# A change to a kernel

A Trainium2 kernel in Tile. Each change is traced through the code before it is run; then its result is given, and at the end why.

## The inputs

From the reference program:

~~~python
D_MODEL = 1024
BATCH = 1
SEQ = 1024
DEPTH = 1
DIFF_HEADS = 4
DIFF_HEAD_DIM = 64
DIFF_VAL_DIM = 2 * DIFF_HEAD_DIM
RET_HEADS = 4
RET_KEY_DIM = 64
RET_VAL_DIM = 128
D_FF = 256 * ((8 * D_MODEL // 3 + 255) // 256)
CONV_WIDTH = 3
Q_BLOCK = 128
RET_CHUNK = 128
NORM_EPS = 1e-6
SUBLN_EPS = 1e-5
SPLIT_SIZES = (
    DIFF_HEADS * DIFF_HEAD_DIM,
    DIFF_HEADS * DIFF_HEAD_DIM,
    DIFF_HEADS * DIFF_HEAD_DIM,
    DIFF_HEADS * DIFF_HEAD_DIM,
    DIFF_HEADS * DIFF_VAL_DIM,
    RET_HEADS * RET_KEY_DIM,
    RET_HEADS * RET_KEY_DIM,
    RET_HEADS * RET_VAL_DIM,
    RET_HEADS * RET_VAL_DIM,
    D_MODEL,
    D_MODEL,
)
D_IN = sum(SPLIT_SIZES)
kernel_name = 'hybrid_diffattn_retention_convffn'
_drawn_inputs = setup_inputs
def setup_inputs(seed: int = 0) -> dict:
    key = jax.random.key(seed)
    ks = jax.random.split(key, 20)
    L, D, F = DEPTH, D_MODEL, D_FF
    nrm = lambda k, shape, fan: jax.random.normal(k, shape, jnp.float32) * (fan ** -0.5)
    gain = lambda k, shape: 1.0 + 0.02 * jax.random.normal(k, shape, jnp.float32)
    return {
        'x': jax.random.normal(ks[0], (BATCH, SEQ, D), jnp.float32),
        'g_mix': gain(ks[1], (L, D)),
        'w_in': nrm(ks[2], (L, D, D_IN), D),
        'lam_q1': 0.1 * jax.random.normal(ks[3], (L, DIFF_HEAD_DIM), jnp.float32),
        'lam_k1': 0.1 * jax.random.normal(ks[4], (L, DIFF_HEAD_DIM), jnp.float32),
        'lam_q2': 0.1 * jax.random.normal(ks[5], (L, DIFF_HEAD_DIM), jnp.float32),
        'lam_k2': 0.1 * jax.random.normal(ks[6], (L, DIFF_HEAD_DIM), jnp.float32),
        'g_diff_sub': gain(ks[7], (L, DIFF_VAL_DIM)),
        'w_diff_proj': nrm(ks[8], (L, DIFF_HEADS * DIFF_VAL_DIM, D), DIFF_HEADS * DIFF_VAL_DIM),
        'w_ret_proj': nrm(ks[9], (L, RET_HEADS * RET_VAL_DIM, D), RET_HEADS * RET_VAL_DIM),
        'w_out': nrm(ks[10], (L, D, D), D),
        'g_ffn': gain(ks[11], (L, D)),
        'w_up': nrm(ks[12], (L, D, 2 * F), D),
        'conv_w': nrm(ks[13], (L, CONV_WIDTH, 2 * F), CONV_WIDTH),
        'conv_b': 0.01 * jax.random.normal(ks[14], (L, 2 * F), jnp.float32),
        'w_down': nrm(ks[15], (L, F, D), F),
        'g_final': gain(ks[16], (D,)),
    }
def setup_inputs(seed=0):
    import zlib
    import numpy as np
    out = dict(_drawn_inputs(seed))
    spreads = {}
    factors = {'lam_q1': 4.679,
     'lam_k1': 3.392,
     'lam_q2': 8.0,
     'g_diff_sub': 6.256,
     'g_ffn': 4.07,
     'conv_b': 8.0,
     'g_final': 2.861}
    for name, (base, spread) in spreads.items():
        noise = np.random.default_rng([zlib.crc32(name.encode()), seed]).standard_normal(out[name].shape)
        drawn = base * np.exp(spread * noise) if base else spread * noise
        out[name] = __import__('jax').numpy.asarray(drawn.astype(out[name].dtype))
    for name, factor in factors.items():
        out[name] = (out[name] * factor).astype(out[name].dtype)
    return out
~~~

## The kernel

This version passes the check below. Parts that the changes do not touch are left out, as marked.

~~~python
import math
from contextlib import ExitStack
from functools import partial
import numpy as np
import concourse.bass as bass
import concourse.tile as tile
from concourse import mybir
from concourse._compat import with_exitstack
F32 = mybir.dt.float32
F32R = mybir.dt.float32r
AF = mybir.ActivationFunctionType
ALU = mybir.AluOpType
PSUM = bass.MemoryType.PSUM
P = 128
S = 1024
D = 1024
NST = S // P
KB = D // P
NH = 4
HD = 64
DV = 128
# ... lines 22 to 28 left out
GAMMAS = (1.0 - 2.0 ** (-5.0 - np.arange(NH, dtype=np.float32))).astype(np.float32)
LOG_G = np.log(GAMMAS).astype(np.float32)
SLOPES = [2.0 ** (-8.0 * (h + 1.0) / NH) for h in range(NH)]
# ... lines 32 to 35 left out
PAR_GAIN = PAR_SUB + 1
PAR_N = PAR_GAIN + 3 * KB
C_ID = 0
C_DT = C_ID + P
# ... lines 40 to 42 left out
C_N = C_ONE + P
# ... lines 44 to 54 left out
def _weights(w_in, w_diff, w_ret, w_out, w_up, w_down):
    units = {}
    out = []
    def add(name, block):
# ... lines 59 to 75 left out
    blocks = [np.arange(j * P, (j + 1) * P) for j in range(KB)]
# ... lines 77 to 111 left out
def hybrid_block(ctx: ExitStack, tc: tile.TileContext, units, xT, wall, lams, pars, consts, dist, out):
    nc = tc.nc
    one = ctx.enter_context(tc.tile_pool(name="one", bufs=1))
    tp = ctx.enter_context(tc.tile_pool(name="tp", bufs=2))
    dram = ctx.enter_context(tc.tile_pool(name="dram", bufs=1, space=bass.MemoryType.DRAM))
    small = ctx.enter_context(tc.tile_pool(name="small", bufs=4))
    def t4(tag, name, dt=F32, shape=(P, 1024)):
        return tp.tile(list(shape), dt, tag=tag, name=name, bufs=BUFS[tag])
    cst = one.tile([P, C_N], F32, name="cst")
    par = one.tile([P, PAR_N], F32, name="par")
    nc.sync.dma_start(out=par, in_=pars)
    ident = cst[:, C_ID : C_ID + P]
# ... lines 124 to 128 left out
    def gain(i, k):
        at = PAR_GAIN + i * KB + k
        return par[:, at : at + 1]
    def split(src, hi, lo, engine=nc.vector):
        nc.scalar.activation(hi, src, AF.Copy)
        engine.tensor_tensor(lo, src, hi.bitcast(F32), op=ALU.subtract)
    class Queue:
        last = None
        def load(self, out, in_):
            with tc.issue_after(self.last):
                inst = nc.sync.dma_start(out=out, in_=in_)
            self.last = inst.ins
        def load_unit(self, out, name):
            at, width = units[name]
            self.load(out, wall[at : at + P * width].rearrange("(p c) -> p c", p=P))
    queue = Queue()
    table = one.tile([P, 1], F32, name="table")
    def weight(name, tag=None, engine=nc.vector, parts=1):
        n = "_".join(map(str, name))
        at, width = units[name]
        raw = t4("wraw", f"raw_{n}")
        if isinstance(tag, list):
            hi, lo = tag
        elif tag:
            hi, lo = (t4(tag, f"{a}_{n}", F32R) for a in ("hi", "lo"))
        else:
            hi, lo = (t4(f"w{a}", f"{a}_{n}", F32R) for a in ("hi", "lo"))
        block = wall[at : at + P * width].rearrange("(p c) -> p c", p=P)
        for i in range(parts):
            cs = slice(i * width // parts, (i + 1) * width // parts)
            queue.last = nc.sync.dma_start(out=raw[:, cs], in_=block[:, cs]).ins
            split(raw[:, cs], hi[:, cs], lo[:, cs], engine)
        return hi, lo
# ... lines 162 to 168 left out
    def channel_major(ps, w, act, n, c):
        cs = slice(c * 512, (c + 1) * 512)
        product(ps, [(tuple(t[:, k * P : (k + 1) * P] for t in w), tuple(t[:, cs] for t in act(k))) for k in range(n)])
# ... lines 172 to 174 left out
    class Squares:
        def __init__(self, ssum, cs, name, defer=False):
# ... lines 177 to 182 left out
        def add(self, src):
# ... lines 184 to 190 left out
            self.waiting.append((sq, nc.vector if self.defer or self.n == KB else nc.gpsimd))
# ... lines 192 to 211 left out
    first_half, second_half = slice(0, 512), slice(512, S)
    def part(ps, ws, acts, start, stop, cols=slice(0, 512)):
        n = 3 * len(ws)
        i = 0
        for (w, at), a in zip(ws, acts):
            for x, y in ((0, 0), (0, 1), (1, 0)):
                nc.tensor.matmul(
                    ps[:, cols], w[:, x * 512 + at : x * 512 + at + P], a[y][:, cols],
                    start=start and i == 0, stop=stop and i == n - 1, skip_group_check=True,
                )
                i += 1
    HK = KB // 2
    def sub(out, a, b, engine=nc.vector):
        engine.tensor_tensor(out, a, b, op=ALU.subtract)
    def plus(out, a, b, engine=nc.vector):
        engine.tensor_tensor(out, a, b, op=ALU.add)
    def copy(out, a):
        nc.scalar.activation(out, a, AF.Copy)
    class Form:
# ... lines 231 to 235 left out
        def hi(self):
# ... lines 237 to 239 left out
        def lo(self, engine=nc.vector):
            sub(self.t[:, 512:], self.x, self.t[:, 0:512].bitcast(F32), engine)
    n_forms = [0]
    def weight_form(src, name):
        n_forms[0] += 1
        return Form(("whi", "wlo")[n_forms[0] % 2], src, name)
    class Step:
        def __init__(self, label, mm, load=(), sums=(), forms=(), post=()):
            self.label, self.mm, self.load, self.sums, self.forms = label, mm, list(load), list(sums), list(forms)
            self.first, self.pre, self.post = [], [], list(post)
    LOAD, SUMS, HI, LO = 9, 4, 3, 2
    steps, index, behind = [], {}, []
    def step(label, *args, **kwargs):
        index[label] = len(steps)
        steps.append(Step(label, *args, **kwargs))
# ... lines 255 to 258 left out
    def issue(first=-LOAD, end=None):
        n = len(steps)
        for i in range(first, n if end is None else end):
            for ahead, ops in (
                (0, lambda s: s.first), (LOAD, lambda s: s.load), (SUMS, lambda s: s.sums), (HI, lambda s: [f.hi for f in s.forms]),
                (LO, lambda s: [f.lo for f in s.forms]), (0, lambda s: s.pre + [s.mm] + s.post),
            ):
                if 0 <= i + ahead < n:
                    for op in ops(steps[i + ahead]):
                        op()
    def manual():
        return tc.manual_schedule(engines={getattr(mybir.EngineType, n) for n in ("PE", "DVE", "Activation", "Pool")})
    with ExitStack() as first:
        pp = first.enter_context(tc.tile_pool(name="pp", bufs=2, space=PSUM))
        turn = [0]
        def psum(tags, name):
            turn[0] += 1
            return pp.tile([P, 512], F32, tag=tags[turn[0] % len(tags)], name=name)
# ... lines 277 to 282 left out
        for k in range(KB):
            xt = t4("s", f"x{k}")
            tag = "br" if k < 4 else "c" if k < 6 else "vo" if k < 7 else "s"
            hi, lo = (t4(tag, f"u{e}{k}", F32R) for e in range(2))
# ... lines 287 to 308 left out
        for st in range(NST):
            to_va(st, 0, first_ps[st])
        rst_x = [sq.rstd(psum("r", f"tiny_x{c}")) for c, sq in enumerate(squares)]
        rows = [across(rst_x[c], psum("r", f"row_x{c}"), f"x{c}") for c in range(2)]
        wv = [weight(("va", 1, i)) for i in range(2)]
        for st in range(NST):
# ... lines 315 to 330 left out
        for k in range(KB):
            xt = t4("s", f"xn{k}")
            nc.sync.dma_start(out=xt, in_=xT[k * P : (k + 1) * P, :])
            for c in range(2):
                cs = slice(c * 512, (c + 1) * 512)
                normalize(xt[:, cs], xt[:, cs], k, cs, 0, rows[c], hT, (nc.vector, nc.gpsimd)[c])
        for h in range(NH):
            for c in range(2):
                v = va[h][:, 4 * c : 4 * c + 4, :]
                r = rst_x[c].rearrange("p (a b) -> p a b", b=1)
                nc.gpsimd.tensor_tensor(v, v, r.broadcast_to([P, 4, DV]), op=ALU.mult)
        lam_in = t4("at", "lam_in", shape=(P, 2, 2, HD))
# ... lines 343 to 345 left out
        nlam = one.tile([P, 1], F32, name="nlam")
        lsum = one.tile([P, 2], F32, name="lsum")
        lprod = t4("at", "lprod", shape=(P, 2, HD))
        nc.vector.tensor_tensor(lprod, lam_in[:, :, 0, :], lam_in[:, :, 1, :], op=ALU.mult)
        nc.vector.tensor_reduce(lsum, lprod, axis=mybir.AxisListType.X, op=ALU.add)
        nc.scalar.activation(lsum, lsum, AF.Exp)
        nc.vector.tensor_tensor(nlam, lsum[:, 1:2], lsum[:, 0:1], op=ALU.subtract)
        nc.vector.tensor_scalar(nlam, nlam, -LAM_INIT, None, op0=ALU.add)
        def gemm(name, tags, nm, done, engine=nc.vector):
            w = weight(name, engine=engine)
            for c in range(2):
                ps = psum(tags, f"ps{nm}_{c}")
                channel_major(ps, w, of_h, KB, c)
                done(slice(c * 512, (c + 1) * 512), ps)
        oa = []
        ssq_a = one.tile([P, NST * NH], F32, name="ssq_a")
        low, top = slice(0, HD), slice(HD, P)
        def queries_keys(h):
            sc = -(HD**-0.5) / SLOPES[h]
            qs = [t4("br", f"q{m}_{h}", F32R) for m in range(2)]
            tag = "c" if h % 2 else "br"
            ks = [[t4(tag, f"k{e}{m}_{h}", F32R) for e in range(2)] for m in range(2)]
            def queries(cs, ps):
                for q, a, b in ((qs[0], low, top), (qs[1], top, low)):
                    nc.scalar.activation(q[a, cs], ps[a], AF.Copy, scale=sc)
                    nc.vector.scalar_tensor_tensor(
                        q[b, cs], ps[a], sc, q[a, cs].bitcast(F32), op0=ALU.mult, op1=ALU.subtract
                    )
            def keys(cs, ps):
                for (kh, kl), a in zip(ks, (low, top)):
                    for b in (low, top):
                        nc.scalar.activation(kh[b, cs], ps[a], AF.Copy)
                    for b in (low, top):
                        nc.vector.tensor_tensor(kl[b, cs], ps[a], kh[a, cs].bitcast(F32), op=ALU.subtract)
# ... lines 380 to 382 left out
        def attention(h, qs, ks, blocks=(3, 7, 6, 5, 4, 2, 1, 0)):
            if len(oa) == h:
                oa.append(t4("vo", f"oa{h}", shape=(P, NST, DV)))
            for i in blocks:
                width = (i + 1) * P
                row = small.tile([P, 9], F32, tag="row", name=f"row{h}_{i}")
                z, rz, mn, ratio = row[:, 0:2], row[:, 2:4], row[:, 4:8], row[:, 8:9]
                ss = []
                for m in range(2):
                    s = t4("s", f"s{h}_{i}_{m}")
                    low_ = 3e38
                    for c in range(0, width, 512):
                        n = min(512, width - c)
                        ps = psum("x", f"pss{h}_{i}_{m}_{c}")
                        for e, k in enumerate(ks[m]):
                            nc.tensor.matmul(
                                ps[:, : max(n, 256)], qs[m][:, i * P : (i + 1) * P], k[:, c : c + max(n, 256)],
                                start=e == 0, stop=e == 1,
                            )
                        at = mn[:, 2 * m + (c > 0) : 2 * m + (c > 0) + 1]
                        nc.vector.tensor_tensor_reduce(
                            s[:, c : c + n], ps[:, :n], dst_t[:, S - width + c : S - width + c + n], SLOPES[h], low_,
                            op0=ALU.add, op1=ALU.min, accum_out=at,
                        )
                        low_ = at
                    nc.scalar.activation(s[:, :width], s[:, :width], AF.Exp, bias=low_, scale=-1.0, accum_out=z[:, m : m + 1])
                    ss.append(s)
                nc.vector.reciprocal(rz, z)
                nc.vector.scalar_tensor_tensor(ratio, z[:, 0:1], rz[:, 1:2], nlam, op0=ALU.mult, op1=ALU.mult)
                nc.vector.scalar_tensor_tensor(
                    ss[0][:, :width], ss[1][:, :width], ratio, ss[0][:, :width], op0=ALU.mult, op1=ALU.add
                )
                po = psum("r", f"po{h}_{i}")[:, 0:DV]
                for k0 in range(0, i + 1, 4):
                    n = min(4, i + 1 - k0)
                    pt = psum("b", f"pat{h}_{i}_{k0}")
                    for k in range(n):
                        nc.tensor.transpose(pt[:, k * P : (k + 1) * P], ss[0][:, (k0 + k) * P : (k0 + k + 1) * P], ident)
                    at = t4("at", f"at{h}_{i}_{k0}", shape=(P, 512))
                    nc.scalar.activation(at[:, : n * P], pt[:, : n * P], AF.Copy)
                    for k in range(n):
                        kb = k0 + k
                        nc.tensor.matmul(po, at[:, k * P : (k + 1) * P], va[h][:, kb, :], start=kb == 0, stop=kb == i)
                od = oa[h][:, i, :]
                nc.vector.tensor_scalar(od, po, rz[:, 0:1], None, op0=ALU.mult)
                jk = t4("kd", f"jk{h}_{i}", shape=(P, DV))
                nc.scalar.activation(jk, od, AF.Square, accum_out=ssq_a[:, h * NST + i : h * NST + i + 1])
# ... lines 430 to 441 stand in the diff
            gemm((name, p), "g", f"{name}{p}", lambda cs, ps: copy(t[:, cs], ps), nc.gpsimd)
            spill(name, p, t)
        t_saved = []
        def h_sums():
            for k in range(HK):
                a, b = t4("vo", f"ta{k}"), t4("br", f"tb{k}")
                for t, e in ((a, k), (b, k + HK)):
                    plus(t, hT[0][e].bitcast(F32), hT[1][e].bitcast(F32))
                b11, b12, b21, b22 = a[:, 0:512], a[:, 512:], b[:, 0:512], b[:, 512:]
                sub(b11, b12, b11)
                sub(b12, b22, b12)
                sub(b22, b22, b11)
                sub(b21, b21, b22)
                t_saved.append([dram.tile([P, S], F32, name=f"t_saved{e}_{k}") for e in range(2)])
                for t, d in zip((a, b), t_saved[k]):
                    nc.sync.dma_start(out=d, in_=t)
        h_sides = {(p, k): [t[k + q][:, cs] for t in hT] for p, q, cs in ((1, 0, first_half), (2, HK, first_half), (3, HK, second_half)) for k in range(HK)}
        def h_side(p, k, tag=None):
            if tag:
                t = t4(tag, f"ht{p}_{k}", F32R)
                hi, lo = t[:, 0:512], t[:, 512:]
            else:
                hi, lo = (t[k][:, second_half] for t in hT)
            e, cs = {5: (0, first_half), 7: (0, second_half), 4: (1, first_half), 6: (1, second_half)}[p]
            nc.sync.dma_start(out=lo.bitcast(F32), in_=t_saved[k][e][:, cs])
            split(lo.bitcast(F32), hi, lo)
            h_sides[p, k] = hi, lo
        class Pair:
            def __init__(self, i, name, e, func, done):
                self.i, self.names, self.func, self.done = i, ((name, e), (name, e + 1)), func, done
                self.label = f"{name}{e}"
                self.tags = ("wraw", "wraw") if i % 2 == 0 else ("vo", "g")
            def load(self, q):
                t = t4(self.tags[q], f"raw{q}_{self.label}")
                queue.load_unit(t, self.names[q])
                if q == 0:
                    self.a11, self.a12 = t[:, 0:512], t[:, 512:]
                else:
                    self.a21, self.a22 = t[:, 0:512], t[:, 512:]
            def finish(self, q, cs, src):
                if self.func != AF.Copy or src is not None:
                    z = self.z[q][:, cs]
                    nc.scalar.activation(z, z if src is None else src, self.func)
            def add(self, p):
                side = {1: "a11", 2: "a12", 5: "a21", 6: "s2", 7: "a11", 3: "a12", 4: "a22"}[p]
                w = weight_form(lambda: getattr(self, side), f"w{self.label}_{p}")
                into_a = p in (1, 6, 7, 4)
                def mm():
                    if p == 1:
                        self.a = psum("g", f"pa_{self.label}")
                    if p in (2, 5):
                        self.b = psum("x", f"pb{p}_{self.label}")
                    part(
                        self.a if into_a else self.b, [(w.t, k * P) for k in range(HK)],
                        [h_sides[p, k] for k in range(HK)], p in (1, 2, 5), True,
# ... lines 497 to 508 stand in the diff
                    post.append(post_2)
                elif p == 5:
                    load.append(partial(self.load, 1))
                    def sums_5():
                        sub(self.a11, self.a11, self.a21)
                        self.s2 = t4("at", f"s2_{self.label}", shape=(P, 512))
                        sub(self.s2, self.a22, self.a11)
                        plus(self.a21, self.a21, self.a22)
                    def post_5():
                        self.z.append(t4("s", f"z1_{self.label}"))
                        copy(self.z[1][:, second_half], self.b)
                    sums.append(sums_5)
                    post.append(post_5)
                elif p == 6:
                    post.append(lambda: copy(self.z[0][:, second_half], self.a))
                elif p == 3:
                    sums.append(lambda: sub(self.a12, self.a12, self.s2))
                    def post_3():
                        z = self.z[0][:, second_half]
                        plus(z, z, self.b)
                    post.append(post_3)
                elif p == 7:
                    def post_7():
                        z = self.z[1][:, second_half]
                        plus(z, z, self.a)
                        self.finish(0, slice(0, S), None)
                        self.done(0, self.z[0])
                    post.append(post_7)
                else:
                    def post_4():
                        self.finish(1, first_half, self.a)
                        self.finish(1, second_half, None)
# ... lines 541 to 555 stand in the diff
            for e, p in ((0, 6), (1, 1), (0, 3), (0, 7), (1, 2), (0, 4), (1, 5)):
                if i + e < len(pairs):
                    pairs[i + e].add(p)
        qk = queries_keys(0)
# ... lines 560 to 566 stand in the diff
        for name in ("qr", "kr"):
            for p in range(2):
                retention_product(name, p)
        for k in range(HK):
            h_side(5, k)
        for p, tag in ((6, "br"), (7, "br")):
            for k in range(HK):
                h_side(p, k, tag)
        def urgent():
            return tc.high_priority(tc.cur_priority - level)
        with urgent():
            attention(3, *qk, (5, 4))
        with manual():
            issue(end=2)
        with urgent():
            attention(3, *qk, (2, 1, 0))
        with manual():
            issue(2, 4)
        for k, tag in enumerate(("br", "c", "c", "c")):
# ... lines 586 to 729 stand in the diff
    class Resident:
        def __init__(self, name, first, second, sums):
            self.name, self.tags, self.sums = name, (first, second), sums
            self.tiles = ({}, {})
            self.s24 = {}
        def load(self, k, q):
            tiles = self.tiles[q % 2]
            if q < 2:
                tiles[k] = t4(self.tags[q][k], f"{self.name}{'uv'[q]}{k}")
            queue.load_unit(tiles[k][:, q // 2 * 512 : q // 2 * 512 + 512], (self.name, k, q))
        def sum2(self, k):
            u, v = (t[k] for t in self.tiles)
            sub(u[:, 0:512], u[:, 0:512], u[:, 512:])
            if k % 2 == 0:
                self.pair = t4(self.sums, f"{self.name}s2_{k}")
            self.s24[k] = self.pair[:, k % 2 * 512 : k % 2 * 512 + 512]
            sub(self.s24[k], v[:, 512:], u[:, 0:512])
        def sum1(self, k):
            u, v = (t[k] for t in self.tiles)
            plus(u[:, 512:], u[:, 512:], v[:, 512:])
    class Loaded(Resident):
        def loads(self, p, k):
            return []
        def prepare(self, p, k):
            if p == 6:
                self.sum2(k)
            if p == 5:
                self.sum1(k)
            if p == 3:
                sub(self.s24[k], self.tiles[1][k][:, 0:512], self.s24[k])
# ... lines 760 to 763 left out
    class Streamed(Resident):
        def loads(self, p, k):
            return []
        def prepare(self, p, k):
# ... lines 768 to 774 left out
            if p == 7:
                sub(v[:, 0:512], v[:, 0:512], v[:, 512:])
            if p == 3:
                plus(v[:, 0:512], v[:, 0:512], u[:, 0:512])
# ... lines 779 to 783 left out
    def seven_parts(name, order, n, weights, act_loads, act_sums, act_side, tag, evict, squared, tails):
        banks = {}
        def matmuls(p, forms, k, ds, cols, last):
            if k == 0:
                for d in range(4):
                    if p in (1, 2, 5):
                        banks["a" if p == 1 else "b", d] = bank("a" if p == 1 else "b", f"{name}{p}_{d}")
            for d in ds:
                ps = banks["a" if p in (1, 6, 7, 4) else "b", d]
                part(ps, [(w.t, d * P) for w, _ in forms], [a.halves for _, a in forms], p in (1, 2, 5) and k == 0, last, cols)
        def out(p, d, cols):
            evict(p, d, banks["a" if p in (1, 6, 7, 4) else "b", d], cols)
        for p in order:
            n_last, columns = tails[p] if p in tails else (0, ())
            late = []
            for k in range(n):
                forms = (
                    weight_form(partial(weights.side, p, k), f"w{name}{p}_{k}"),
                    Form(tag(p, k), partial(act_side, p, k), f"a{name}{p}_{k}"),
                )
                load = weights.loads(p, k) + act_loads(p, k)
                sums = [partial(weights.prepare, p, k), *act_sums(p, k)]
                if k < n - n_last:
                    post = [partial(out, p, d, slice(0, 512)) for d in range(4)] if k == n - 1 else []
                    if k == n - 1:
                        behind.extend((len(steps) + 1 + d, partial(squared, p, d, slice(0, 512))) for d in range(4))
                    mm = partial(matmuls, p, [forms], k, range(4), slice(0, 512), k == n - 1)
                    step((name, p, k), mm, load, sums, forms, post=post)
                else:
                    late.append((forms, load, sums))
            for c, cols in enumerate(columns):
                for d in range(4):
                    mine = late if c + d == 0 else []
                    mm = partial(matmuls, p, [f for f, _, _ in late], n - 1, [d], cols, True)
                    step(
                        (name, p, "d", c, d), mm, [x for _, y, _ in mine for x in y], [x for _, _, y in mine for x in y],
                        [x for y, _, _ in mine for x in y], post=[partial(out, p, d, cols), partial(squared, p, d, cols)],
                    )
    TARGET = {
# ... lines 823 to 825 left out
    def into(x, squares, complete=None):
        def rows(p, cols):
            block, cs, done = TARGET[p]
            return block, slice(cs.start + cols.start, cs.start + cols.stop), done
        def evict(p, d, ps, cols):
            block, cs, done = rows(p, cols)
# ... lines 832 to 834 left out
        def squared(p, d, cols):
            block, cs, done = rows(p, cols)
            for sq in squares:
                if done and sq.cs.start < cs.stop and cs.start < sq.cs.stop:
                    sq.add(x[block + d][:, sq.cs])
# ... lines 840 to 871 left out
    for d in range(KB):
        x2.append(t4("h1" if d < HK else "s", f"x2_{d}"))
        x2_saved.append(dram.tile([P, S], F32, name=f"x2_saved{d}"))
        queue.load(x2[d], xT[d * P : (d + 1) * P, :])
    def merged_side(p, k):
        b11, b12 = (merged[k][:, c] for c in (first_half, second_half))
        b21, b22 = (merged[k + HK][:, c] for c in (first_half, second_half))
        t1, t2 = t12[k][:, 0:512], t12[k][:, 512:]
        return {1: b11, 2: b21, 6: t2, 5: t1, 7: b12, 3: b22, 4: t2}[p]
    def merged_sum4(k):
        t2 = t12[k][:, 512:]
# ... lines 883 to 905 left out
    def side_ops(p, k, src):
        def hi():
# ... lines 908 to 910 left out
    def normalized(i, j, k):
        def go():
            y, row = b(i, j, k), (norm1 if j == 1 else norm2).row
            at = k + (HK if i == 2 else 0)
            nc.vector.scalar_tensor_tensor(y, y, gain(1, at), row, op0=ALU.mult, op1=ALU.mult)
        return go
    t1 = {}
# ... lines 918 to 931 left out
    def up_step(f, p, src, banks, start, load=(), sums=(), post=()):
        w = weight_form(src, f"wf{p}_{f}")
        tag = "a" if banks is bank_a else "b"
        def mm():
            if start:
                banks[f] = bank(tag, f"up{p}_{f}")
            up_matmuls(banks[f], p, w, start)
# ... lines 939 to 959 left out
    def up_rest(f):
# ... lines 961 to 976 left out
        load = [partial(raw_up, raws, n, f, t) for raws, n, t in zip((raw_g, raw_u), ("zg", "zu"), tags)]
# ... lines 978 to 982 left out
        up_step(f, 7, a11, bank_a, False, post=[zu2_u3])
        up_step(
            f, 3, a12, bank_c, False, sums=[lambda: sub(a12(), a12(), s2[f])],
            post=[
# ... lines 987 to 990 left out
        up_step(f, 4, a22, bank_a, False, post=[lambda: copy(zu[f][:, n1], bank_a[f])])
# ... lines 992 to 1006 left out
    def gate_ops(f):
# ... lines 1008 to 1032 left out
        def sums(j):
            k = f // 2
            even, odd = y_of[f - 1], y_of[f]
            b11, b12, b21, b22 = even[:, first_half], even[:, second_half], odd[:, first_half], odd[:, second_half]
# ... lines 1037 to 1042 left out
        ops = [
# ... lines 1044 to 1054 left out
    gated = {}
# ... lines 1056 to 1059 left out
        gated[p, k] = gated["pair"][:, n % 2 * 512 : n % 2 * 512 + 512]
# ... lines 1061 to 1085 left out
    def at(label, *ops):
# ... lines 1087 to 1142 left out
        for j, ops in enumerate(gate_ops(f)):
# ... lines 1144 to 1164 left out
def arrange(inputs):
    a = {k: np.asarray(v) for k, v in inputs.items()}
    units, blocks = _weights(a["w_in"][0], a["w_diff_proj"][0], a["w_ret_proj"][0], a["w_out"][0], a["w_up"][0], a["w_down"][0])
# ... lines 1168 to 1181 left out
def build(units, arrays):
    import concourse.bacc as bacc
    nc = bacc.Bacc("TRN2", target_bir_lowering=False, num_devices=1)
    args = [nc.dram_tensor(f"in_{n}", a.shape, mybir.dt.from_np(a.dtype), kind="ExternalInput").ap() for n, a in arrays.items()]
# ... lines 1186 to 1195 left out
~~~

## The check

Each version is built for the chip and then run in the instruction-level simulator with its race detector on. The run must end, and the outputs must be finite and agree with the reference within bounds. A version can fail by a data race, a semaphore race, a deadlock, NaN or inf, wrong values, a read of memory that it has not written, or a refusal by the build. The simulator fills memory that was never written with NaN and refuses most reads of bytes that still belong to an earlier tile. Tile gives a tile its slot at its first write; tiles of one tag take their slots in the order in which the code first writes them, while other ready work may be reordered; a deadlock over slots is found when the kernel is built.

## Change 1, to the kernel above

~~~diff
--- before.py
+++ after.py
@@ -430,12 +430,19 @@
         qd_c = cst[:, C_QD : C_QD + 2 * P].rearrange("p (a b s) -> p a b s", a=2, b=1)
         kd_c = cst[:, C_KD : C_KD + NH].rearrange("p (h d) -> p h d", d=1)
         spilled = {}
+        values = dram.tile([P, NH, S], F32, name="values")
+        queries_and_keys = dram.tile([P, 4, S], F32, name="queries_and_keys")
         def spill(name, i, t):
-            spilled[name, i] = dram.tile([P, S], F32, name=f"{name}_saved{i}")
+            if name == "vr":
+                spilled[name, i] = values[:, i, :]
+            elif name in ("qr", "kr"):
+                spilled[name, i] = queries_and_keys[:, i + (0 if name == "qr" else 2), :]
+            else:
+                spilled[name, i] = dram.tile([P, S], F32, name=f"{name}_saved{i}")
             nc.sync.dma_start(out=spilled[name, i], in_=t)
         def loaded(name, i, tag):
             t = t4(tag, f"{name}{i}_in")
-            queue.last = nc.sync.dma_start(out=t, in_=spilled[name, i]).ins
+            queue.load(t, spilled[name, i])
             return t
         def retention_product(name, p):
             t = t4("br", f"{name}{p}")
@@ -497,12 +504,12 @@
                     )
                 load, sums, post = [], [], []
                 if p == 1:
-                    load.append(partial(self.load, 0))
                     def post_1():
                         self.z = [t4("s", f"z0_{self.label}")]
                         copy(self.z[0][:, first_half], self.a)
                     post.append(post_1)
                 elif p == 2:
+                    load.append(partial(self.load, 0))
                     def post_2():
                         z = self.z[0][:, first_half]
                         plus(z, z, self.b)
@@ -541,15 +548,10 @@
                         self.done(1, self.z[1])
                     post.append(post_4)
                 step((self.i, p), mm, load, sums, [w], post)
-        vT = []
         pairs = []
-        for name, n, func in (("gr", NH, AF.Silu), ("ga", KB, AF.Sigmoid), ("gt", KB, AF.Sigmoid), ("vr", NH, AF.Copy)):
+        for name, n, func in (("vr", NH, AF.Copy), ("gr", NH, AF.Silu), ("ga", KB, AF.Sigmoid), ("gt", KB, AF.Sigmoid)):
             for e in range(0, n, 2):
-                if name == "vr":
-                    done = lambda q, z: vT.append(z)
-                else:
-                    done = lambda q, z, name=name, e=e: spill(name, e + q, z)
-                pairs.append(Pair(len(pairs), name, e, func, done))
+                pairs.append(Pair(len(pairs), name, e, func, lambda q, z, name=name, e=e: spill(name, e + q, z)))
         for i, p in ((0, 1), (0, 2), (1, 1), (1, 2), (0, 5), (0, 6), (0, 3), (0, 7), (1, 5), (0, 4)):
             pairs[i].add(p)
         for i in range(1, len(pairs)):
@@ -560,7 +562,7 @@
         for h in range(NH - 1):
             attention(h, *qk)
             qk = queries_keys(h + 1)
-            if h == 1:
+            if h == 0:
                 h_sums()
         attention(3, *qk, (3, 7, 6))
         level = tc.cur_priority
@@ -586,144 +588,193 @@
             h_side(4, k, tag)
         gd = one.tile([P, 1], F32, name="gd")
         nc.vector.tensor_scalar(gd, par[:, PAR_SUB : PAR_SUB + 1], 1.0 - LAM_INIT, None, op0=ALU.mult)
-        def branch(o, ssq, of, nm, tags, finish):
-            r = one.tile([P, NST * NH], F32, name=f"rstd_{nm}")
+        def at_step(i, *ops):
+            steps[i].post.extend(ops)
+        def load_with(i, *ops):
+            steps[i + LOAD].load[:0] = ops
+        def act_step(label, ps, w, acts, c, load=(), forms=(), post=()):
+            cs = slice(c * 512, (c + 1) * 512)
+            def mm():
+                ps[c] = psum("gx", f"ps_{label}_{c}")
+                part(ps[c], [(w.t, k * P) for k in range(NH)], [[t[:, cs] for t in acts[k]] for k in range(NH)], True, True)
+            step((label, c), mm, load, (), forms, [partial(op, cs, lambda: ps[c]) for op in post])
+        def projection(name, j, acts, load, done, behind=()):
+            raw, ps = {}, {}
+            def load_raw():
+                raw[0] = t4("wraw", f"raw_{name}{j}")[:, 0:512]
+                queue.load_unit(raw[0], (name, j))
+            w = weight_form(lambda: raw[0], f"w{name}_{j}")
+            for c in range(2):
+                act_step(
+                    f"{name}{j}", ps, w, acts, c, [load_raw, *load] if c == 0 else (), [w] if c == 0 else (),
+                    [lambda cs, ps: done(cs, ps())],
+                )
+            steps[-1].post.extend(behind)
+        def head_scales(ssq, r):
             nc.scalar.activation(r, ssq, AF.Sqrt, bias=eps_s, scale=1.0 / DV)
             nc.vector.reciprocal(r, r)
-            for i in range(4):
-                ri = r[:, i * 8 : (i + 1) * 8].rearrange("p (a b) -> p a b", b=1)
-                nc.vector.tensor_tensor(o[i], o[i], ri.broadcast_to([P, 8, DV]), op=ALU.mult)
-            res = []
-            for h in range(NH):
-                hi, lo = (t4(tags[h][e], f"{nm}{e}{h}", F32R) for e in range(2))
-                for c in range(2):
-                    pt = psum("b", f"pt{nm}{h}_{c}")
-                    for k in range(4):
-                        st = 4 * c + k
-                        nc.tensor.transpose(pt[:, k * P : (k + 1) * P], of(h, st), ident)
-                    cs = slice(c * 512, (c + 1) * 512)
-                    finish(h, pt, hi[:, cs], lo[:, cs], cs)
-                res.append((hi, lo))
-            return res
-        def finish_a(h, pt, hi, lo, cs):
-            nc.scalar.activation(hi, pt, AF.Copy, scale=gd)
-            nc.vector.scalar_tensor_tensor(lo, pt, gd, hi.bitcast(F32), op0=ALU.mult, op1=ALU.subtract)
-        aT = branch(
-            oa, ssq_a, lambda h, st: oa[h][:, st, :], "a", (("vo", "c"), ("vo", "s"), ("vo", "s"), ("vo", "vo")), finish_a
-        )
-        with manual():
-            issue(4)
-        merged = [None] * KB
-        MERGED = ("br",) * 5 + ("s", "s", "vo")
-        merged[0] = loaded("ga", 0, MERGED[0])
-        rq, rk = ([loaded(name, p, "h1") for p in range(2)] for name in ("qr", "kr"))
-        for p in range(2):
-            q = rq[p].rearrange("p (c s) -> p c s", c=NST)
-            nc.vector.tensor_tensor(q, q, qd_c[:, p].broadcast_to([P, NST, P]), op=ALU.mult)
-        for j in range(1, 5):
-            merged[j] = loaded("ga", j, MERGED[j])
-        sgr = [loaded("gr", h, "h0") for h in range(NH)]
-        vr = []
-        orr = []
+        def scale_heads(o, r):
+            nc.vector.tensor_tensor(o, o, r.rearrange("p (a b) -> p a b", b=1).broadcast_to([P, 8, DV]), op=ALU.mult)
+        def turned(blocks, name):
+            pt = psum("b", name)
+            for k, t in enumerate(blocks):
+                nc.tensor.transpose(pt[:, k * P : (k + 1) * P], t, ident)
+            return pt
+        aT = [None] * NH
+        rstd_a = one.tile([P, NST * NH], F32, name="rstd_a")
+        pt_a = {}
+        def turn_a(h):
+            for c in range(2):
+                pt_a[h, c] = turned([oa[h][:, 4 * c + k, :] for k in range(4)], f"pta{h}_{c}")
+        def finish_a(h):
+            aT[h] = [t4(tag, f"a{e}{h}", F32R) for e, tag in enumerate((("s", "s"), ("vo", "c"), ("vo", "vo"), ("vo", "vo"))[h])]
+            hi, lo = aT[h]
+            for c, cs in enumerate((first_half, second_half)):
+                nc.scalar.activation(hi[:, cs], pt_a[h, c], AF.Copy, scale=gd)
+            for c, cs in enumerate((first_half, second_half)):
+                nc.vector.scalar_tensor_tensor(
+                    lo[:, cs], pt_a[h, c], gd, hi[:, cs].bitcast(F32), op0=ALU.mult, op1=ALU.subtract
+                )
+        heads = [(h, h // 2, (low, top)[h % 2], slice(h * DV, (h + 1) * DV)) for h in range(NH)]
         ssq_r = one.tile([P, NST * NH], F32, name="ssq_r")
-        qz = t4("g", "qz", shape=(P, 2, 2, 2, P))
-        nc.gpsimd.memset(qz, 0.0)
-        heads = [(h, h // 2, slice((h % 2) * HD, (h % 2 + 1) * HD), slice(h * DV, (h + 1) * DV)) for h in range(NH)]
-        ready = {}
-        def chunk_inputs(c):
-            cs = slice(c * P, (c + 1) * P)
-            q = qz[:, c % 2]
-            for p in range(2):
-                for e, rows in ((0, low), (1, top)):
-                    nc.gpsimd.tensor_copy(q[rows, p, e, :], rq[p][rows, cs])
-            pv = psum("b", f"pv{c}")
-            for i in range(NH):
-                nc.tensor.transpose(pv[:, i * P : (i + 1) * P], vT[i][:, cs], ident)
-            if c % 2 == 0:
-                vr.append(t4("br", f"vr{c}", shape=(P, 2, 512)))
-            v = vr[c // 2][:, c % 2, :]
-            copy(v, pv)
-            pst = psum("r", f"pst{c}")
-            for p in range(2):
-                nc.tensor.matmul(
-                    pst[:, p * 256 : (p + 1) * 256], rk[p][:, cs], q[:, p].rearrange("p e s -> p (e s)"), start=True, stop=True
-                )
-            sc = t4("at", f"rs{c}", shape=(P, 512))
-            nc.vector.tensor_tensor(sc, pst, cst[:, C_DT : C_DT + NH * P], op=ALU.mult)
-            kd = None
-            if c + 1 < NST:
-                pk = psum("b", f"pk{c}")[:, 0:256]
+        rstd_r = one.tile([P, NST * NH], F32, name="rstd_r")
+        or_saved = [dram.tile([P, 2, NH * DV], F32, name=f"or_saved{i}") for i in range(NST // 2)]
+        qz = [t4(tag, f"qz{p}", shape=(P, 2, P)) for p, tag in enumerate(("st", "kd"))]
+        for q in qz:
+            nc.gpsimd.memset(q, 0.0)
+        state = t4("st", "state", shape=(P, 2, DV))
+        def chunk(c):
+            t = {}
+            def load():
+                x = t4("s", f"chunk{c}")
+                t["v"], t["q"], t["k"] = x[:, 0:512], x[:, 512:768], x[:, 768:1024]
+                cs = slice(c * P, (c + 1) * P)
+                queue.load(x[:, 0:512].rearrange("p (a s) -> p a s", a=4), values[:, :, cs])
+                queue.load(x[:, 512:].rearrange("p (a s) -> p a s", a=4), queries_and_keys[:, :, cs])
+            def inputs():
+                for h, p, rows, hs in heads:
+                    nc.vector.tensor_tensor(
+                        qz[p][rows, h % 2, :], t["q"][rows, p * P : (p + 1) * P], qd_c[rows, p, 0, :], op=ALU.mult
+                    )
+                t["pv"] = turned([t["v"][:, i * P : (i + 1) * P] for i in range(NH)], f"pv{c}")
+                if c + 1 < NST:
+                    t["pk"] = turned([t["k"][:, p * P : (p + 1) * P] for p in range(2)], f"pk{c}")[:, 0:256]
+            def scores():
+                t["x"] = t4(("vo", "c")[c % 2], f"vo{c}")
+                t["vr"], t["o"] = t["x"][:, 0:512], t["x"][:, 512:]
+                copy(t["vr"], t["pv"])
+                t["ps"] = psum("r", f"pst{c}")
                 for p in range(2):
-                    nc.tensor.transpose(pk[:, p * P : (p + 1) * P], rk[p][:, cs], ident)
-                kd = t4("kd", f"kd{c}", shape=(P, 256))
-                nc.vector.tensor_tensor(
-                    kd.rearrange("p (h d) -> p h d", h=NH), pk.rearrange("p (h d) -> p h d", h=NH),
-                    kd_c.broadcast_to([P, NH, HD]), op=ALU.mult,
-                )
-            ready[c] = q, v, sc, kd
-        def chunk(c, state):
-            q, v, sc, kd = ready.pop(c)
-            new = None
-            if kd is not None:
-                pu = psum("r", f"pu{c}")
-                for p in range(2):
-                    vs = slice(p * 256, (p + 1) * 256)
-                    nc.tensor.matmul(pu[:, vs], kd[:, p * P : (p + 1) * P], v[:, vs], start=True, stop=True)
-                new = t4("st", f"state{c}", shape=(P, 2, DV))
+                    nc.tensor.matmul(
+                        t["ps"][:, p * 256 : (p + 1) * 256], t["k"][:, p * P : (p + 1) * P],
+                        qz[p].rearrange("p e s -> p (e s)"), start=True, stop=True,
+                    )
+                if c + 1 < NST:
+                    t["kd"] = t4("kd", f"kd{c}", shape=(P, 256))
+                    nc.vector.tensor_tensor(
+                        t["kd"].rearrange("p (h d) -> p h d", h=NH), t["pk"].rearrange("p (h d) -> p h d", h=NH),
+                        kd_c.broadcast_to([P, NH, HD]), op=ALU.mult,
+                    )
+            def decayed():
+                t["sc"] = t4("at", f"rs{c}", shape=(P, 512))
+                nc.vector.tensor_tensor(t["sc"], t["ps"], cst[:, C_DT : C_DT + NH * P], op=ALU.mult)
+                if c + 1 < NST:
+                    t["pu"] = psum("r", f"pu{c}")
+                    for p in range(2):
+                        vs = slice(p * 256, (p + 1) * 256)
+                        nc.tensor.matmul(
+                            t["pu"][:, vs], t["kd"][:, p * P : (p + 1) * P], t["vr"][:, vs], start=True, stop=True
+                        )
+            def output():
+                t["po"] = psum("r", f"por{c}")
+                for h, p, rows, hs in heads:
+                    nc.tensor.matmul(t["po"][:, hs], t["sc"][:, hs], t["vr"][:, hs], start=True, stop=c == 0)
+                    if c:
+                        nc.tensor.matmul(t["po"][:, hs], qz[p][:, h % 2, :], state[:, p, :], start=False, stop=True)
+            def update():
+                copy(t["o"], t["po"])
+                if c + 1 == NST:
+                    return
                 for h, p, rows, hs in heads:
                     if c:
                         nc.vector.scalar_tensor_tensor(
-                            new[rows, p, :], state[rows, p, :], math.exp(float(LOG_G[h]) * P), pu[rows, hs], op0=ALU.mult, op1=ALU.add
+                            state[rows, p, :], state[rows, p, :], math.exp(float(LOG_G[h]) * P), t["pu"][rows, hs],
+                            op0=ALU.mult, op1=ALU.add,
                         )
                     else:
-                        nc.vector.tensor_copy(new[rows, p, :], pu[rows, hs])
-            po = psum("r", f"por{c}")
-            for h, p, rows, hs in heads:
-                nc.tensor.matmul(po[:, hs], sc[:, hs], v[:, hs], start=True, stop=c == 0)
-                if c:
-                    nc.tensor.matmul(po[:, hs], q[:, p, h % 2, :], state[:, p, :], start=False, stop=True)
-            if c % 2 == 0:
-                orr.append(t4("h0", f"or{c}", shape=(P, 2 * NH, DV)))
-            od = orr[c // 2][:, c % 2 * NH : (c % 2 + 1) * NH, :]
-            nc.vector.tensor_copy(od.rearrange("p h d -> p (h d)"), po)
-            for h in range(NH):
-                jk = t4("kd", f"jkr{c}_{h}", shape=(P, DV))
-                nc.scalar.activation(jk, od[:, h, :], AF.Square, accum_out=ssq_r[:, c * NH + h : c * NH + h + 1])
-            return new
-        state = None
-        chunk_inputs(0)
+                        nc.vector.tensor_copy(state[rows, p, :], t["pu"][rows, hs])
+            def squared():
+                for h, p, rows, hs in heads:
+                    jk = t4("kd", f"jkr{c}_{h}", shape=(P, DV))
+                    nc.scalar.activation(jk, t["o"][:, hs], AF.Square, accum_out=ssq_r[:, c * NH + h : c * NH + h + 1])
+                nc.sync.dma_start(out=or_saved[c // 2][:, c % 2, :], in_=t["o"])
+            return load, [inputs, scores, decayed, output, update, squared]
+        n_gates = len(steps)
+        CHUNKS, PERIOD = 26, 6
         for c in range(NST):
-            if c + 1 < NST:
-                chunk_inputs(c + 1)
-            state = chunk(c, state)
-        def gated(j, name, b, g):
-            w = weight((name, j))
-            for c in range(2):
-                cs = slice(c * 512, (c + 1) * 512)
-                ps = psum("gx", f"ps{name}{j}_{c}")
-                channel_major(ps, w, lambda k: b[k], NH, c)
-                nc.vector.tensor_tensor(g[:, cs], g[:, cs], ps, op=ALU.mult)
-        for j in (0, 1, 2, 3, 4, 7, 5, 6):
-            if merged[j] is None:
-                merged[j] = loaded("ga", j, MERGED[j])
-            gated(j, "pa", aT, merged[j])
-        def finish_r(h, pt, hi, lo, cs):
-            y = t4("at", f"y{h}_{cs.start}", shape=(P, 512))
-            nc.vector.tensor_tensor(y, pt, sgr[h][:, cs], op=ALU.mult)
-            split(y, hi, lo)
-        rT = branch(orr, ssq_r, lambda h, st: orr[st // 2][:, st % 2 * NH + h, :], "r", ("cc", "cc", ("br", "br"), ("br", "br")), finish_r)
+            load, ops = chunk(c)
+            load_with(CHUNKS + PERIOD * c - LOAD, load)
+            for i, op in enumerate(ops):
+                at_step(CHUNKS + PERIOD * c + i, op)
+        at_step(16, partial(head_scales, ssq_a, rstd_a))
+        for h in range(NH):
+            at_step(18 + h, lambda h=h: scale_heads(oa[h], rstd_a[:, h * NST : (h + 1) * NST]))
+            at_step(n_gates - 7 + h, partial(turn_a, h))
+            at_step(n_gates - 6 + h, partial(finish_a, h))
+        MERGED = ("br",) * 5 + ("s", "s", "vo")
+        merged, gates, rT, pt_r, y_r, orr, sgr = [None] * KB, {}, [], {}, {}, {}, {}
+        def load_merged(j):
+            merged[j] = loaded("ga", j, MERGED[j])
+        def load_gate(j):
+            gates[j] = loaded("gt", j, "s")
+        def times(t):
+            def go(cs, ps):
+                nc.vector.tensor_tensor(t()[:, cs], t()[:, cs], ps, op=ALU.mult)
+            return go
+        for j in range(KB):
+            projection("pa", j, aT, [partial(load_merged, j)], times(lambda j=j: merged[j]))
+        def load_or(i):
+            orr[i] = t4("h0", f"or{i}", shape=(P, 2 * NH, DV))
+            queue.load(orr[i].rearrange("p a d -> p (a d)"), or_saved[i].rearrange("p a d -> p (a d)"))
+        def load_sgr(h):
+            sgr[h] = loaded("gr", h, "h0")
+        def turn_r(h, c):
+            pt_r[h, c] = turned([orr[st // 2][:, st % 2 * NH + h, :] for st in range(4 * c, 4 * c + 4)], f"ptr{h}_{c}")
+        def gate_r(h, c):
+            if c == 0:
+                rT.append([t4("h1", f"r{e}{h}", F32R) for e in range(2)])
+            y_r[h, c] = t4("at", f"y{h}_{c}", shape=(P, 512))
+            cs = slice(c * 512, (c + 1) * 512)
+            nc.vector.tensor_tensor(y_r[h, c], pt_r[h, c], sgr[h][:, cs], op=ALU.mult)
+            copy(rT[h][0][:, cs], y_r[h, c])
+        def lower_r(h, c):
+            cs = slice(c * 512, (c + 1) * 512)
+            sub(rT[h][1][:, cs], y_r[h, c], rT[h][0][:, cs].bitcast(F32))
+        for i in range(NST // 2):
+            load_with(n_gates + 1 + i // 2, partial(load_or, i))
+            load_with(n_gates + 3 + i // 2, partial(load_sgr, i))
+        at_step(n_gates - 1, partial(head_scales, ssq_r, rstd_r))
+        for i in range(NST // 2):
+            at_step(n_gates + 5 + i // 2, lambda i=i: scale_heads(orr[i], rstd_r[:, i * 8 : (i + 1) * 8]))
+        for n in range(2 * NH):
+            h, c = n // 2, n % 2
+            at_step(n_gates + 6 + n, partial(turn_r, h, c))
+            at_step(n_gates + 7 + n, partial(gate_r, h, c))
+            at_step(n_gates + 8 + n, partial(lower_r, h, c))
         t12 = []
-        for j in (0, 4, 1, 5, 2, 6, 3, 7):
-            g = loaded("gt", j, "s")
-            gated(j, "pr", rT, g)
-            nc.vector.tensor_tensor(merged[j], merged[j], g, op=ALU.add)
+        def merge(j):
+            plus(merged[j], merged[j], gates[j])
             if j >= HK:
                 b11, b12, b22 = merged[j - HK][:, 0:512], merged[j - HK][:, 512:], merged[j][:, 512:]
                 t12.append(t4("vo", f"t12_{j - HK}"))
                 t1, t2 = t12[-1][:, 0:512], t12[-1][:, 512:]
-                nc.vector.tensor_tensor(t1, b12, b11, op=ALU.subtract)
-                nc.vector.tensor_tensor(t2, b22, t1, op=ALU.subtract)
-                nc.gpsimd.tensor_tensor(b12, b22, b12, op=ALU.subtract)
+                sub(t1, b12, b11)
+                sub(t2, b22, t1)
+                sub(b12, b22, b12)
+        for j in (0, 4, 1, 5, 2, 6, 3, 7):
+            projection("pr", j, rT, [partial(load_gate, j)], times(lambda j=j: gates[j]), [partial(merge, j)])
+        with manual():
+            issue(4)
     pq = ctx.enter_context(tc.tile_pool(name="pq", bufs=4, space=PSUM, reuse_waits="tile"))
     def bank(tag, name):
         return pq.tile([P, 512], F32, tag=tag, name=name)
~~~

### Trace

1. Inventory, in diff order.
 - Spill: `values` and `queries_and_keys` are DRAM tiles; `loaded` goes through `queue.load`.
 - `Pair`: raw load 0 moves from p=1 to p=2.
 - Pair order: vr comes first, and every pair spills.
 - `h_sums` moves from h==1 to h==0 (tags vo, br).
 - Retention becomes six ops per chunk hung on the gate steps (tags s, st, kd, vo, c, at; PSUM b, r).
 - aT: tags s, vo, c; projections use wraw and PSUM g/x; or/sgr use h0, rT uses h1, gates use s, t12 uses vo.
 - `issue(4)` moves to the end.

2. Step numbers. There are 2+2+4+4 = 12 pairs. The first ten `add` calls give steps 0-9, i=1..10 give seven each (10-79), and i=11 gives (6,3,7,4) at 80-83. So `n_gates` = 84. The pa projections are 84-99 and the pr ones 100-115.

3. Is a11 there before its form? Pair 0 has p=2 at step 1, so its load issues at iteration 1-9 = -8; the form of step 0 is taken at -3. Pair 1: load at -6, form of step 2 at -1. Middle pair: p=1 at base+1, p=2 at base+4, load at base-5, form at base-2. The load precedes the form everywhere.

4. Who writes `values` before chunk 0 reads it? Pair 0 spills z0 at step 7 and z1 at step 9. Pair 1 has p=7 at 13 and p=4 at 15. Chunk 0 uses `load_with(17, load)`, inserted at `steps[26].load` and run at iteration 17. All four vr slices are written by 15. qr and kr are spilled by `retention_product` at indices 0,1 and 2,3, so `x[:, 512:768]` is q and `768:1024` is k. The spill and load overlap in DRAM tiles that Tile tracks. A DMA pair on one queue is not ordered by the queue, per the Trainium skill's DMA page, but the tracked dependence supplies the completion wait.

5. Were the edited steps already issued? `issue(2, 4)` reaches load lists up to step 12 and posts up to 3. The earliest additions are post 16 and load list 26. Nothing is lost.

6. Chunk order. Ops of chunk c sit at 26+6c..31+6c; chunk 7 ends at 73. qz is written by `inputs` at 26+6c, read by scores (27+6c) and output (29+6c), and rewritten at 32+6c. Its other halves come from the memset and are never overwritten: each head writes only its `rows` in its own `h % 2` plane. `state` is written for the four (rows, p) pairs, which cover 128 partitions by 2 by DV, at 30, before the first read at 35. Output c reads it before update c rewrites it. Chunk 7 skips pk, kd, pu and the update, all behind the same kind of test.

7. PSUM in the chunk. b: pv and pk, two buffers, both drained in scores. r: pst, then pu, then por. por needs a third turn of two buffers; pst is drained by the `t["sc"]` multiply before por is opened. No cycle. In por, each head runs start=True and then its accumulation before the next head's start, so the bank-wide clearing of bits, which the Trainium skill's PSUM page describes, harms only bits of finished heads. The data stays.

8. Operands. qd_c is [P,2,1,P], so `qd_c[rows, p, 0, :]` is [64,128], matching q and qz, with both SBUF inputs on the same rows. GpSimd only does the SBUF memset. `copy(t["o"], t["po"])` is ScalarE from PSUM. `(name, j)` units were 512 wide before (`channel_major` with NH=4 blocks of 128), which fits `raw[:, 0:512]` and a form whose low half starts at 512.

9. kd and st slots: does qz1 starve kd? It keeps one kd slot; kd_c dies in decayed (28+6c), before the jkr tiles at 31+6c. That needs two slots. The kd and st counts are in the left-out `BUFS`; the old st held an old and a new state together, so two is implied. For kd the deciding count is unprinted.

10. vo, which likely holds at least 6, since old aT took five beside merged[7]. During chunks: oa 4, one odd pair's raw, one even chunk's x = 6. Raw of pair 11 loads at 77-9 = 68; pair 9's last form is taken at 67 and chunk 6 ends at 67. At the end: `turn_a` at 77..80 and `finish_a` at 78..81. Step 79 appends finish_a(1) before turn_a(2), and oa0 is free. finish(2) takes two after oa1 and oa2 are free; finish(3) takes two with oa3 freed: five, and at most six with raw 11. merged[7] loads at 89, after the raw dies.

11. c: three side-4 tiles plus odd chunks, then aT lo1 at 79 after chunk 7 ends at 73. That is four, and odd-head keys already take four.

12. Can SP block on itself? merged[0] loads at iteration 75 in br and may wait for a side-6 tile, last used at step 80. Raw 84 stands ahead of it, and loads for steps up to 83 were issued earlier; raw 86, behind it, is first needed at 83. merged[4] at 83 waits at most for side 7 at 82. Spills are not tied to the load queue's chain. No cycle.

13. or/sgr. Prepending gives the order or1, or0, raw94 at iteration 85, or3/or2 at 86, sgr at 87 and 88. Uses: scale at 89 and 90, turn_r from 90, gate_r from 91. With only two wraw slots raw94 waits for step 90's low part at iteration 88, still ahead of 90. h0 tiles hT die by 81, and eight new ones replace eight. or_saved halves are written by 73, with layout `c % 2` by NH*DV matching `st % 2 * NH + h`; ssq_r slice 8i..8i+7 matches too.

14. rT: the last lower_r is at 84+8+7 = 99, before pr at 100. y and b tiles: each step's posts run lower(n-2), gate(n-1), turn(n), so slots are released before reuse. aT is complete at 81, before 84.

15. Merging: order 0,4,1,5.. makes merged[j-4] final before merge(j); t1 reads b12 before `sub(b12, b22, b12)`. gates hold gt, last spilled at step 83, loads from 91. Tag s at its fullest here is a0's two, merged 5 and 6, and gates; a later gate waits until step 99 and its raw is queued before it.

16. h_sums at h==0: it runs with oa0 the only oa tile live and, in br, head 1's two queries, less pressure on br than at h==1; hT is complete before.

17. Whether `steps` is reset for later phases is in left-out lines; the old code also left steps in it. Forecast: the riskiest access is chunk 0's read of `values`, closed by iteration 17 against the last spill at step 15. Hidden `BUFS` counts, giving a deadlock, are the residual risk. A pass is expected.

Verdict before the run: it passes the check (chance of passing: 75 in 100).

### Result

The version passed the check. It also gave the right result on a Trainium2 chip.

## Why change 1 passed

A near version deadlocked:

~~~text
DeadlockException: Deadlock detected!
Tile vo4_4135 (needed by I-4136, InstActivation from kernel.py::229) is waiting for a slot of tag 'vo' of pool 'tp' (bufs=6); all of that tag's slots are held by oa0_923, oa1_1414, oa2_1857, oa3_2300, raw0_ga6_3730, raw0_gt2_4115.
Tile raw1_gt2_4246 (needed by I-4247, InstDMACopy from kernel.py::139) is waiting for a slot of tag 'g' of pool 'tp' (bufs=1); all of that tag's slots are held by raw1_ga6_3868.
If the tiles on a line above must be live at the same time, raise bufs= for their tag or give some of them another tag.
  line 1244, in kernel: nc = build(units, arrays)
[cut]
~~~

From that version to this one:

~~~diff
--- before.py
+++ after.py
@@ -505,5 +505,4 @@
                 load, sums, post = [], [], []
                 if p == 1:
-                    load.append(partial(self.load, 0))
                     def post_1():
                         self.z = [t4("s", f"z0_{self.label}")]
@@ -511,4 +510,5 @@
                     post.append(post_1)
                 elif p == 2:
+                    load.append(partial(self.load, 0))
                     def post_2():
                         z = self.z[0][:, first_half]
~~~

The tightest place is tag `vo`, which the message gives as `bufs=6`. While the chunks run, `oa0` to `oa3` hold four slots, an odd pair's first raw tile one, and an even chunk's `vo{c}` one.

For pair 7 (`ga6`), p=7 is step 55. Its low form, the last read of `a11`, is issued at iteration 53. Chunk 4 opens `vo4` in `scores` at step 51. Pair 9 (`gt2`) has p=1 at step 60 and p=2 at step 63. With `load.append(partial(self.load, 0))` under `elif p == 2`, `raw0_gt2` is loaded at 63-9 = 54, after `raw0_ga6` is finished, so six slots suffice.

Under `if p == 1` the load falls at 60-9 = 51, and loads precede posts in an iteration. `raw0_ga6` and `raw0_gt2` then both hold slots beside the four `oa` tiles, and `vo4` is the seventh. Its ScalarE copy stands in manual order before the form copies at 52 that lead to the release of `raw0_ga6`. The message lists exactly these six holders. The rule is in the message (six slots, all held) and in the code (`issue` order). The `g` line for `raw1_gt2` appears beside it; its load is issued later, so it is likely a consequence.

The trace in hindsight. The forecast was right. Step 10 decided it: four `oa`, "one odd pair's raw, one even chunk's x = 6", with the inferred six now confirmed by the message. Its hand check took pair 11 (load 68, previous form 67, chunk 6 ending at 67), which recounts correctly. It did not run chunk 4, where the near version stopped. Step 3 checked the moved load only for being early enough; its lateness is what frees the slot. Steps 9, 12, 13 and 15 leaned on unprinted `BUFS` counts for `kd`, `st`, `br`, `wraw` and `s`, and step 17 on left-out lines. The pass settles these doubts for the build and the simulator, and the reported right result covers the chip.

To carry over. When a change moves a load in a hand-ordered software pipeline, check both ends: it must precede its first reader, and it must not open its tile while the previous tile of that tag is still unread if that leaves no slot for a tile whose first write stands in manual order before the work that leads to the previous tile's release. Count slots for each chunk, a middle one included, against `bufs`.
